# A change to a kernel

A Trainium2 kernel in Tile. Each change is traced through the code before it is run; then its result is given, and at the end why.

## The inputs

From the reference program:

~~~python
D_MODEL = 1024
BATCH = 1
SEQ = 512
DEPTH = 1
N_Q_HEADS = 16
N_KV_HEADS = 2
HEAD_DIM = 64
Q_PER_KV = N_Q_HEADS // N_KV_HEADS
WINDOW = 128
BLOCK = 128
ROPE_THETA = 500000.0
ROPE_DIM = HEAD_DIM // 4
ATTN_W = N_Q_HEADS * HEAD_DIM
KV_W = N_KV_HEADS * HEAD_DIM
CONV_CH = D_MODEL
CONV_WIDTH = 31
D_FF = 2816
PLE_DIM = 256
EPS = 1e-6
NEG_INF = -1e30
SPLIT_SIZES = (ATTN_W, KV_W, KV_W, 2 * CONV_CH, 2 * D_MODEL)
D_IN = sum(SPLIT_SIZES)
kernel_name = "hybrid_swa_sink_conformer_conv_macaron_ple"
_drawn_inputs = setup_inputs
def setup_inputs(seed: int = 0) -> dict:
    key = jax.random.key(seed)
    ks = jax.random.split(key, 32)
    def nrm(k, shape, scale):
        return jax.random.normal(k, shape, jnp.float32) * scale
    def gain(k, shape):
        return 1.0 + 0.05 * jax.random.normal(k, shape, jnp.float32)
    L = DEPTH
    return {
        "x": nrm(ks[0], (BATCH, SEQ, D_MODEL), 1.0),
        "p": nrm(ks[1], (DEPTH, BATCH, SEQ, PLE_DIM), 1.0),
        "ffn1_norm": gain(ks[2], (L, D_MODEL)),
        "ffn1_wgu": nrm(ks[3], (L, D_MODEL, 2 * D_FF), D_MODEL ** -0.5),
        "ffn1_wdown": nrm(ks[4], (L, D_FF, D_MODEL), D_FF ** -0.5),
        "mix_norm": gain(ks[5], (L, D_MODEL)),
        "w_in": nrm(ks[6], (L, D_MODEL, D_IN), D_MODEL ** -0.5),
        "q_norm": gain(ks[7], (L, HEAD_DIM)),
        "k_norm": gain(ks[8], (L, HEAD_DIM)),
        "sinks": nrm(ks[9], (L, N_Q_HEADS), 0.5),
        "attn_proj": nrm(ks[10], (L, ATTN_W, D_MODEL), ATTN_W ** -0.5),
        "dw_w": nrm(ks[11], (L, CONV_WIDTH, CONV_CH), CONV_WIDTH ** -0.5),
        "dw_b": nrm(ks[12], (L, CONV_CH), 0.02),
        "conv_ln_g": gain(ks[13], (L, CONV_CH)),
        "conv_ln_b": nrm(ks[14], (L, CONV_CH), 0.02),
        "conv_proj": nrm(ks[15], (L, CONV_CH, D_MODEL), CONV_CH ** -0.5),
        "w_out": nrm(ks[16], (L, D_MODEL, D_MODEL), D_MODEL ** -0.5),
        "ffn2_norm": gain(ks[17], (L, D_MODEL)),
        "ffn2_wgu": nrm(ks[18], (L, D_MODEL, 2 * D_FF), D_MODEL ** -0.5),
        "ffn2_wdown": nrm(ks[19], (L, D_FF, D_MODEL), D_FF ** -0.5),
        "ple_proj": nrm(ks[20], (L, PLE_DIM, D_MODEL), PLE_DIM ** -0.5),
        "ple_norm": gain(ks[21], (L, D_MODEL)),
        "ple_gate_norm": gain(ks[22], (L, D_MODEL)),
        "ple_gate_w": nrm(ks[23], (L, D_MODEL, D_MODEL), D_MODEL ** -0.5),
    }
def setup_inputs(seed=0):
    import zlib
    import numpy as np
    out = dict(_drawn_inputs(seed))
    spreads = {}
    factors = {'ffn1_norm': 2.785,
     'mix_norm': 2.999,
     'q_norm': 8.0,
     'k_norm': 8.0,
     'sinks': 59.437,
     'dw_b': 4.876,
     'conv_ln_g': 3.26,
     'conv_ln_b': 8.0,
     'ffn2_norm': 3.318,
     'ple_gate_norm': 53.808,
     'ple_norm': 8.0}
    for name, (base, spread) in spreads.items():
        noise = np.random.default_rng([zlib.crc32(name.encode()), seed]).standard_normal(out[name].shape)
        drawn = base * np.exp(spread * noise) if base else spread * noise
        out[name] = __import__('jax').numpy.asarray(drawn.astype(out[name].dtype))
    for name, factor in factors.items():
        out[name] = (out[name] * factor).astype(out[name].dtype)
    return out
~~~

## The kernel

This version passes the check below.

~~~python
from contextlib import ExitStack
import concourse.bass as bass
import concourse.tile as tile
from concourse import mybir
from concourse._compat import with_exitstack
from concourse.masks import make_identity
F32 = mybir.dt.float32
F32R = mybir.dt.float32r
I32 = mybir.dt.int32
AF = mybir.ActivationFunctionType
ALU = mybir.AluOpType
AX = mybir.AxisListType
P = 128
S = 512
NT = S // P
D = 1024
KD = D // P
FF = 2816
KF = FF // P
NH = 16
NKV = 2
HD = 64
NPAIR = NH // 2
W = 128
TAPS = 31
PAD = TAPS - 1
PLE = 256
KP = PLE // P
EPS = 1e-6
PIECE = 1024
ORDER = """
a0 K0 b0 a1 b1 Q0 A0 a2 a3 b2 A1 E0 V0 b3 A2 E1 Q1 V1 a4 A3 b4 E2 E3 a5 A4 E4
b5 V2 A5 V3 a6 E5 a7 b6 A6 V4 b7 g0 g1 A7 g2 g3 V5 h0 E6 g4 V6 g5 g6 E7 h1 V7
g7 p0 h2 p1 p2 L0 p3 p4 p5 p6 p7 h3 h4 h5 h6 h7
"""
@with_exitstack
def hybrid_layer(ctx: ExitStack, tc: tile.TileContext, a: dict, out: bass.AP):
    nc = tc.nc
    const = ctx.enter_context(tc.tile_pool(name="const", bufs=1))
    wraw = ctx.enter_context(tc.tile_pool(name="wraw", bufs=3))
    wspl = ctx.enter_context(tc.tile_pool(name="wspl", bufs=3))
    act = ctx.enter_context(tc.tile_pool(name="act", bufs=1))
    tmp = ctx.enter_context(tc.tile_pool(name="tmp", bufs=6))
    small = ctx.enter_context(tc.tile_pool(name="small", bufs=4))
    psum = ctx.enter_context(tc.tile_pool(name="psum", bufs=4, space=bass.MemoryType.PSUM))
    def ps_tile(name):
        return psum.tile([P, S], F32, tag="ps", name=name, bufs=8 - NPF)
    def pf_tile(name):
        return psum.tile([P, S], F32, tag="pf", name=name, bufs=NPF)
    def ftile(name):
        return act.tile([P, S], F32, tag="a", name=name, bufs=NBIG)
    def rtile(name):
        return act.tile([P, S], F32R, tag="a", name=name, bufs=NBIG)
    NBIG = 60
    NPF = 4
    def ttile(name):
        return tmp.tile([P, S], F32, tag="t", name=name)
    ident = const.tile([P, P], F32, name="ident")
    make_identity(nc, ident)
    ones = const.tile([P, P], F32, name="ones")
    nc.vector.memset(ones, 1.0)
    def cload(key, shape):
        t = const.tile(shape, F32, name=f"c_{key}")
        nc.sync.dma_start(t, a[key])
        return t
    def split_into(hi, lo, src, scale=None, eng=nc.vector):
        if scale is None:
            nc.scalar.activation(hi, src, AF.Copy)
            eng.tensor_tensor(lo, src, hi.bitcast(F32), op=ALU.subtract)
        else:
            nc.scalar.activation(hi, src, AF.Copy, scale=scale)
            nc.vector.scalar_tensor_tensor(
                lo, src, scale, hi.bitcast(F32), op0=ALU.mult, op1=ALU.subtract
            )
    def split(name, src, scale=None):
        hi, lo = rtile(f"{name}_h"), rtile(f"{name}_l")
        split_into(hi, lo, src, scale)
        return hi, lo
    def piece(src, eng=nc.vector):
        n = src.shape[1]
        raw = wraw.tile([P, PIECE], F32, tag="raw", name="raw")
        hi = wspl.tile([P, PIECE], F32R, tag="hi", name="whi")
        lo = wspl.tile([P, PIECE], F32R, tag="lo", name="wlo")
        nc.sync.dma_start(raw[:, 0:n], src)
        split_into(hi[:, 0:n], lo[:, 0:n], raw[:, 0:n], eng=eng)
        return hi, lo
    def mm3(ps, w, x, start, stop):
        nc.tensor.matmul(ps, w[1], x[0], start=start, stop=False)
        nc.tensor.matmul(ps, w[0], x[0], start=False, stop=False)
        nc.tensor.matmul(ps, w[0], x[1], start=False, stop=stop)
    def part(w, s):
        return w[0][:, s], w[1][:, s]
    def rsqrt(name, v, n):
        y = small.tile([P, n], F32, tag=f"y{n}", name=f"{name}_y", bufs=2 if n > 8 else 4)
        h = small.tile([P, n], F32, tag=f"h{n}", name=f"{name}_h", bufs=2)
        nc.vector.tensor_single_scalar(
            h.bitcast(I32), v.bitcast(I32), 1, op=ALU.logical_shift_right
        )
        nc.vector.tensor_scalar(
            y.bitcast(I32), h.bitcast(I32), -1, 0x5F3759DF, op0=ALU.mult, op1=ALU.add
        )
        nc.vector.tensor_scalar(h, v, -0.5, None, op0=ALU.mult)
        for _ in range(3):
            b = small.tile([P, n], F32, tag=f"b{n}", name=f"{name}_b", bufs=2)
            nc.vector.tensor_tensor(b, y, y, op=ALU.mult)
            nc.vector.tensor_tensor(b, b, h, op=ALU.mult)
            nc.vector.scalar_tensor_tensor(y, b, 1.5, y, op0=ALU.add, op1=ALU.mult)
        return y
    def colsum(name, acc):
        ps = ps_tile(f"{name}_cs")
        for t in range(NT):
            nc.tensor.matmul(
                ps[:, t : t + 1], acc[:, t * P : (t + 1) * P], ones[:, 0:1], start=True, stop=True
            )
        return ps[:, 0:NT]
    def mean_rstd(name, acc, n):
        ps = colsum(name, acc)
        v = small.tile([P, NT], F32, tag="v", name=f"{name}_v")
        nc.vector.tensor_scalar(v, ps, 1.0 / n, EPS, op0=ALU.mult, op1=ALU.add)
        return rsqrt(name, v, NT)
    def spread(name, r):
        dg = tmp.tile([P, NT, P], F32, tag="t", name=f"{name}_dg")
        nc.vector.tensor_tensor(
            dg,
            ident.unsqueeze(1).broadcast_to([P, NT, P]),
            r.unsqueeze(2).broadcast_to([P, NT, P]),
            op=ALU.mult,
        )
        ps = ps_tile(f"{name}_sp")
        nc.tensor.matmul(ps, ones, dg.rearrange("p t q -> p (t q)"), start=True, stop=True)
        rb = tmp.tile([P, S], F32, tag="rb", name=f"{name}_rb", bufs=3)
        nc.scalar.copy(rb, ps)
        return rb
    class SumSq:
        def __init__(self, name):
            self.name = name
            self.acc = tmp.tile([P, S], F32, tag="acc", name=f"{name}_acc", bufs=2)
            self.n = 0
        def add(self, v, on_act=False):
            to = self.acc if self.n == 0 else ttile(f"{self.name}_sq{self.n}")
            if on_act:
                nc.scalar.activation(to, v, AF.Square)
            else:
                nc.gpsimd.tensor_tensor(to, v, v, op=ALU.mult)
            if self.n:
                nc.gpsimd.tensor_tensor(self.acc, self.acc, to, op=ALU.add)
            self.n += 1
    g_all = const.tile([P, 8, KD], F32, name="g_all")
    nc.scalar.dma_start(g_all, a["gains"])
    g_ffn1, g_mix, g_ffn2, g_gate, g_ple, dwb, lng, lnb = (g_all[:, i] for i in range(8))
    xt = const.tile([P, KD, S], F32, name="xt")
    x = [xt[:, k] for k in range(KD)]
    h = []
    ss = SumSq("n1")
    first = None
    for k in range(KD):
        nc.sync.dma_start(x[k], a["xT"][k])
        if k % 4 == 0:
            first_raw = wraw.tile([P, PIECE], F32, tag="raw", name=f"rawf{k}")
            first_hi = wspl.tile([P, PIECE], F32R, tag="hi", name=f"whif{k}")
            first_lo = wspl.tile([P, PIECE], F32R, tag="lo", name=f"wlof{k}")
            first = (first or []) + [(first_hi, first_lo)]
        s = slice((k % 4) * 256, (k % 4) * 256 + 256)
        nc.sync.dma_start(first_raw[:, s], a["wgu1"][k // 4][:, s])
        split_into(first_hi[:, s], first_lo[:, s], first_raw[:, s])
        h.append(split(f"h1_{k}", x[k], g_ffn1[:, k : k + 1]))
        ss.add(x[k], on_act=True)
    masks = qcs = kcs = gqk = sinks = dww = None
    def consts():
        nonlocal masks, qcs, kcs, gqk, sinks, dww
        masks = cload("masks", [P, 2, 2 * W])
        cs = ttile("cs")[:, 0 : NT * 32].rearrange("p (t i d) -> p t i d", t=NT, i=2)
        nc.sync.dma_start(cs, a["cs"])
        gq = cload("gq", [P, HD])
        gk = cload("gk", [P, HD])
        sinks = cload("sinks", [P, NH])
        dww = cload("dww", [P, KD, TAPS])
        def table(name, g):
            tab = const.tile([P, NT, 2, 16], F32, name=name)
            for i, src, dst in ((0, 0, 0), (0, 8, 8), (1, 8, 0), (1, 0, 8)):
                nc.gpsimd.tensor_tensor(
                    tab[:, :, i, dst : dst + 8],
                    cs[:, :, i, dst : dst + 8],
                    g[:, src : src + 8].unsqueeze(1).broadcast_to([P, NT, 8]),
                    op=ALU.mult,
                )
            return tab
        qcs, kcs = table("qcs", gq), table("kcs", gk)
        gqk = const.tile([P, HD - 16], F32, name="gqk")
        nc.gpsimd.tensor_tensor(gqk, gq[:, 16:HD], gk[:, 16:HD], op=ALU.mult)
    def ffn(tag, wgu, wdown, h, ss, first, after):
        rb = None
        acts = []
        for i in range(KF):
            if i == 0 and first is not None:
                ws = first
            else:
                ws = [piece(wgu[2 * i + kh]) for kh in range(2)]
            pg, pu = pf_tile(f"{tag}_g{i}"), ps_tile(f"{tag}_u{i}")
            for k in range(KD):
                w = ws[k // 4]
                c = (k % 4) * 256
                for j, ps in enumerate((pg, pu)):
                    mm3(ps, part(w, slice(c + j * P, c + (j + 1) * P)), h[k], k == 0, k == KD - 1)
            if rb is None:
                r = mean_rstd(f"{tag}_n", ss.acc, D)
                rb = spread(f"{tag}_n", r)
            if i == 1 and first is not None:
                consts()
            g = ttile(f"{tag}_gs{i}")
            nc.vector.tensor_tensor(g, pg, rb, op=ALU.mult)
            nc.scalar.activation(g, g, AF.Silu)
            u = ttile(f"{tag}_us{i}")
            nc.vector.tensor_tensor(u, pu, rb, op=ALU.mult)
            nc.vector.tensor_tensor(u, u, g, op=ALU.mult)
            acts.append(split(f"{tag}_a{i}", u))
        for o in range(KD):
            ps = pf_tile(f"{tag}_d{o}")
            for k0 in range(0, KF, 8):
                kn = min(8, KF - k0)
                w = piece(wdown[o][:, k0 * P : (k0 + kn) * P])
                for k in range(k0, k0 + kn):
                    mm3(ps, part(w, slice((k - k0) * P, (k - k0 + 1) * P)), acts[k], k == 0, k == KF - 1)
            nc.vector.scalar_tensor_tensor(x[o], ps, 0.5, x[o], op0=ALU.mult, op1=ALU.add)
            after(o)
    def next_norm(tag, gain):
        h, ss = [], SumSq(f"{tag}_ss")
        def after(o):
            h.append(split(f"{tag}_h{o}", x[o], gain[:, o : o + 1]))
            ss.add(x[o])
        return h, ss, after
    h2, ss2, after = next_norm("mix", g_mix)
    ffn("f1", a["wgu1"], a["wd1"], h, ss, first, after)
    def proj(tag, w_piece, h, nk=KD, off=0, bank=None):
        ps = (bank or pf_tile)(tag)
        for k in range(nk):
            c = off + k * P
            mm3(ps, part(w_piece, slice(c, c + P)), h[k], k == 0, k == nk - 1)
        return ps
    us, ys, pas = [None] * KD, [None] * KD, [None] * KD
    def conv_in(c):
        pas[c] = proj(f"ca{c}", piece(a["wzc"][2 * c]), h2)
    def conv_gate(c):
        pb = proj(f"cb{c}", piece(a["wzc"][2 * c + 1]), h2)
        sg = ttile(f"sg{c}")
        nc.vector.tensor_tensor(sg, pb, rb2, op=ALU.mult)
        nc.scalar.activation(sg, sg, AF.Sigmoid)
        nc.gpsimd.tensor_tensor(sg, sg, rb2, op=ALU.mult)
        us[c] = ftile(f"u{c}")
        nc.vector.tensor_tensor(us[c], pas[c], sg, op=ALU.mult)
        with tc.high_priority(offset=-800):
            conv(c)
    def conv(c):
        u = us[c]
        ys[c] = y = ftile(f"y{c}")
        nc.vector.tensor_scalar(
            y, u, dww[:, c, PAD:TAPS], dwb[:, c : c + 1], op0=ALU.mult, op1=ALU.add
        )
        for d in range(1, TAPS):
            wk = dww[:, c, PAD - d : TAPS - d]
            yd, ud = y[:, d:S], u[:, 0 : S - d]
            if c in (0, 2, 4):
                t = tmp.tile([P, S], F32, tag="ct", name=f"ct{c}_{d}", bufs=2)[:, 0 : S - d]
                nc.scalar.activation(t, ud, AF.Copy, scale=wk)
                nc.gpsimd.tensor_tensor(yd, yd, t, op=ALU.add)
            else:
                nc.vector.scalar_tensor_tensor(yd, ud, wk, yd, op0=ALU.mult, op1=ALU.add)
    def heads_rsqrt(tag, zs, n, scale):
        v = small.tile([P, NT * n], F32, tag=f"hv{n}", name=f"{tag}_v", bufs=2)
        for t, z3 in enumerate(zs):
            sq = tmp.tile([P, n, HD], F32, tag="t", name=f"{tag}_sq{t}")
            nc.gpsimd.tensor_tensor(sq, z3, z3, op=ALU.mult)
            nc.vector.reduce_sum(v[:, t * n : (t + 1) * n], sq, axis=AX.X)
        c = 1.0 / scale**2
        nc.vector.tensor_scalar(v, v, c / HD, c * EPS, op0=ALU.mult, op1=ALU.add)
        r = rsqrt(tag, v, NT * n)
        return [r[:, t * n : (t + 1) * n] for t in range(NT)]
    def rope(tag, z3, n, tab, t):
        w = tmp.tile([P, n, 16], F32, tag="rope", name=f"{tag}_w", bufs=2)
        cos = tab[:, t, 0].unsqueeze(1).broadcast_to([P, n, 16])
        for d in (0, 8):
            sin = tab[:, t, 1, d : d + 8].unsqueeze(1).broadcast_to([P, n, 8])
            nc.gpsimd.tensor_tensor(w[:, :, d : d + 8], z3[:, :, 8 - d : 16 - d], sin, op=ALU.mult)
        nc.gpsimd.tensor_tensor(z3[:, :, 0:16], z3[:, :, 0:16], cos, op=ALU.mult)
        nc.gpsimd.tensor_tensor(z3[:, :, 0:16], z3[:, :, 0:16], w, op=ALU.add)
    def token_major(tag, pieces, kper, n):
        per = S // n
        banks = [pf_tile(f"{tag}b{b}") for b in range(NT // per)]
        pss = [banks[t % len(banks)][:, (t // len(banks)) * n :][:, 0:n] for t in range(NT)]
        ws = {}
        for t0 in range(0, NT, len(banks)):
            for i, src in enumerate(pieces):
                w = ws[i] = ws[i] if i in ws else piece(src)
                for kk in range(kper):
                    k = i * kper + kk
                    wk = part(w, slice(kk * n, (kk + 1) * n))
                    for t in range(t0, t0 + len(banks)):
                        xk = part(h2[k], slice(t * P, (t + 1) * P))
                        mm3(pss[t], xk, wk, k == 0, k == KD - 1)
        return pss
    kT = [rtile(f"kT{i}") for i in range(2)]
    vp = [act.tile([P, 2, 3, HD], F32R, tag="a", name=f"v{t}", bufs=NBIG) for t in range(NT)]
    def keys_values():
        pss = token_major("kv", [a["wkv"][i] for i in range(2)], 4, 2 * P)
        norm2()
        k3s = []
        for t in range(NT):
            z = ftile(f"zkv{t}")[:, 0 : 2 * P]
            nc.scalar.activation(z, pss[t], AF.Copy, scale=r2k[:, t : t + 1])
            nc.vector.memset(vp[t].bitcast(F32)[:, :, 1], 0.0)
            z4 = z.rearrange("p (b d) -> p b d", d=HD)
            split_into(vp[t][:, 0, 0::2], vp[t][:, 1, 0::2], z4[:, 2:4])
            k3s.append(z4[:, 0:2])
        rk = heads_rsqrt("k", k3s, NKV, 1.0)
        for t, k3 in enumerate(k3s):
            nc.vector.tensor_tensor(k3, k3, rk[t].unsqueeze(2).broadcast_to([P, NKV, HD]), op=ALU.mult)
            rest = k3[:, :, 16:HD]
            nc.gpsimd.tensor_tensor(rest, rest, gqk.unsqueeze(1).broadcast_to([P, NKV, HD - 16]), op=ALU.mult)
            rope(f"k{t}", k3, NKV, kcs, t)
            pt = ps_tile(f"kTp{t}")
            nc.tensor.transpose(pt[:, 0:P], k3.rearrange("p h d -> p (h d)"), ident)
            s = slice(t * P, (t + 1) * P)
            split_into(kT[0][:, s], kT[1][:, s], pt[:, 0:P])
    zq, rq = {}, {}
    def queries(g):
        pss = token_major(f"q{g}_", [a["wq"][4 * g + i] for i in range(4)], 2, S)
        for t in range(NT):
            z = zq[g, t] = ftile(f"zq{g}_{t}")
            nc.scalar.activation(z, pss[t], AF.Copy, scale=r2k[:, t : t + 1])
        z3s = [zq[g, t].rearrange("p (h d) -> p h d", d=HD) for t in range(NT)]
        rq[g] = heads_rsqrt(f"q{g}", z3s, 8, HD**-0.5)
        for t in range(NT):
            rope(f"q{g}_{t}", z3s[t], 8, qcs, t)
    oF = [ftile(f"oF{j}") for j in range(NPAIR)]
    state = {}
    def scores(g, t):
        pt = ps_tile(f"qTp{g}_{t}")
        for j in range(4):
            nc.tensor.transpose(pt[:, j * P : (j + 1) * P], zq[g, t][:, j * P : (j + 1) * P], ident)
        qT = split(f"qT{g}_{t}", pt)
        nk = W if t == 0 else 2 * W
        k0 = max(0, t - 1) * P
        s = [
            act.tile([P, 2, 2 * W], F32, tag="a", name=f"s{g}_{t}_{i}", bufs=NBIG) for i in range(4)
        ]
        m = small.tile([P, 8], F32, tag="m", name=f"m{g}_{t}")
        sk = small.tile([P, 8], F32, tag="sk", name=f"sk{g}_{t}")
        nc.gpsimd.tensor_copy(
            sk.rearrange("p (h j) -> p h j", h=2),
            sinks.rearrange("p (h j) -> p h j", h=2)[:, :, 4 * g : 4 * g + 4],
        )
        mask = masks[:, min(t, 1), 0:nk]
        for hh in range(2):
            rows = slice(hh * HD, (hh + 1) * HD)
            for jj in range(2):
                ps = ps_tile(f"sc{g}_{t}_{hh}_{jj}").rearrange("p (j k) -> p j k", j=2)
                i0 = hh * 2 + jj
                for jl in range(2):
                    j = 2 * jj + jl
                    q = [qT[i][rows, j * P : (j + 1) * P] for i in range(2)]
                    kk = [kT[i][rows, k0 : k0 + nk] for i in range(2)]
                    mm3(ps[:, jl, 0:nk], q, kk, True, True)
                    i = 2 * i0 + jl
                    nc.vector.tensor_tensor_reduce(
                        s[i0][:, jl, 0:nk], ps[:, jl, 0:nk], mask, rq[g][t][:, 2 * j + hh : 2 * j + hh + 1],
                        sk[:, i : i + 1], ALU.add, ALU.max, m[:, i : i + 1],
                    )
        state[g, t] = s, m, sk, nk
    def softmax(g, t):
        s, m, sk, nk = state[g, t]
        es = small.tile([P, 8], F32, tag="es", name=f"es{g}_{t}")
        nc.vector.tensor_tensor(es, sk, m, op=ALU.subtract)
        nc.scalar.activation(es, es, AF.Exp)
        nm = small.tile([P, 8], F32, tag="nm", name=f"nm{g}_{t}")
        nc.vector.tensor_scalar(nm, m, -1.0, None, op0=ALU.mult)
        den = small.tile([P, 8], F32, tag="den", name=f"den{g}_{t}")
        for i in range(8):
            si = s[i // 2][:, i % 2, 0:nk]
            nc.scalar.activation(si, si, AF.Exp, bias=nm[:, i : i + 1], accum_out=den[:, i : i + 1])
        nc.vector.tensor_tensor(den, den, es, op=ALU.add)
        nc.vector.reciprocal(den, den)
        for i in range(8):
            si = s[i // 2][:, i % 2, 0:nk]
            if i in (6, 7):
                nc.scalar.activation(si, si, AF.Copy, scale=den[:, i : i + 1])
            else:
                nc.gpsimd.tensor_scalar(si, si, den[:, i : i + 1], 1.0, op0=ALU.mult, op1=ALU.mult)
    def values(g, t):
        s, _, _, nk = state[g, t]
        k0 = max(0, t - 1) * P
        parts = []
        for hh in range(2):
            for c in range(nk // W):
                pt = ps_tile(f"pT{g}_{t}_{hh}_{c}")
                for j in range(4):
                    nc.tensor.transpose(
                        pt[:, j * P : (j + 1) * P],
                        s[hh * 2 + j // 2][:, j % 2, c * W : (c + 1) * W],
                        ident,
                    )
                parts.append((hh, c, split(f"p{g}_{t}_{hh}_{c}", pt)))
        po = ps_tile(f"o{g}_{t}")
        for n, (hh, c, pr) in enumerate(parts):
            v = vp[k0 // P + c]
            vv = [v[:, i, hh : hh + 2].rearrange("p a d -> p (a d)") for i in range(2)]
            mm3(po, vv, pr, n == 0, n == len(parts) - 1)
        for j in range(4):
            nc.scalar.copy(oF[4 * g + j][:, t * P : (t + 1) * P], po[:, j * P : (j + 1) * P])
    sga = [None] * KD
    def attn_gate(o):
        pg = proj(f"ga{o}", piece(a["wzg"][2 * o], eng=nc.gpsimd), h2)
        sg = sga[o] = ftile(f"sga{o}")
        nc.vector.tensor_tensor(sg, pg, rb2, op=ALU.mult)
        nc.scalar.activation(sg, sg, AF.Sigmoid)
    r2k = const.tile([P, NT], F32, name="r2k")
    rb2 = None
    def norm2():
        nonlocal rb2
        r2 = mean_rstd("mix_n", ss2.acc, D)
        nc.vector.tensor_copy(r2k, r2)
        rb2 = spread("mix_n", r2)
    oT, mas = [], [None] * KD
    def attn_proj(o):
        if o == 0:
            oT.extend(split(f"oT{j}", oF[j]) for j in range(NPAIR))
        pa = proj(f"ap{o}", piece(a["wap"][o]), oT)
        nc.vector.tensor_tensor(sga[o], pa, sga[o], op=ALU.mult)
        mas[o] = sga[o]
    sgb = [None] * KD
    def conv_out_gate(o):
        pg = proj(f"gb{o}", piece(a["wzg"][2 * o + 1], eng=nc.gpsimd), h2)
        sg = sgb[o] = ftile(f"sgb{o}")
        nc.vector.tensor_tensor(sg, pg, rb2, op=ALU.mult)
        nc.scalar.activation(sg, sg, AF.Sigmoid)
    cv = []
    def conv_norm():
        acc = tmp.tile([P, S], F32, tag="acc", name="ln_acc", bufs=2)
        for c in range(KD):
            if c == 1:
                nc.gpsimd.tensor_tensor(acc, ys[0], ys[1], op=ALU.add)
            elif c > 1:
                nc.gpsimd.tensor_tensor(acc, acc, ys[c], op=ALU.add)
        mu = small.tile([P, NT], F32, tag="mu", name="ln_mu")
        nc.vector.tensor_scalar(mu, colsum("ln_m", acc), 1.0 / D, None, op0=ALU.mult)
        mub = spread("ln_m", mu)
        ssl = SumSq("ln_v")
        for c in range(KD):
            nc.vector.tensor_tensor(ys[c], ys[c], mub, op=ALU.subtract)
            ssl.add(ys[c], on_act=True)
        rbl = spread("ln_v", mean_rstd("ln_v", ssl.acc, D))
        for c in range(KD):
            nc.vector.tensor_tensor(ys[c], ys[c], rbl, op=ALU.mult)
            nc.scalar.activation(
                ys[c], ys[c], AF.Silu, bias=lnb[:, c : c + 1], scale=lng[:, c : c + 1]
            )
            cv.append(split(f"cv{c}", ys[c]))
    steps = {
        "K": lambda n: keys_values(),
        "Q": queries,
        "a": conv_in,
        "b": conv_gate,
        "g": attn_gate,
        "p": attn_proj,
        "h": conv_out_gate,
        "L": lambda n: conv_norm(),
        "A": lambda n: scores(n // NT, n % NT),
        "E": lambda n: softmax(n // NT, n % NT),
        "V": lambda n: values(n // NT, n % NT),
    }
    for step in ORDER.split():
        steps[step[0]](int(step[1:]))
    mg = []
    for o in range(KD):
        pc = proj(f"cp{o}", piece(a["wcp"][o]), cv)
        nc.vector.tensor_tensor(sgb[o], pc, sgb[o], op=ALU.mult)
        nc.vector.tensor_tensor(mas[o], mas[o], sgb[o], op=ALU.add)
        mg.append(split(f"mg{o}", mas[o]))
    h3, ss3, after = next_norm("f2", g_ffn2)
    for o in range(KD):
        ps = proj(f"wo{o}", piece(a["wout"][o]), mg)
        nc.vector.tensor_tensor(x[o], ps, x[o], op=ALU.add)
        after(o)
    h4, ss4, after4 = next_norm("pg", g_gate)
    pin = []
    def after(o):
        after4(o)
        if o == KD - 3:
            for k in range(KP):
                t = ttile(f"pin{k}")
                nc.sync.dma_start(t, a["pT"][k])
                pin.append(split(f"pin{k}", t))
    ffn("f2", a["wgu2"], a["wd2"], h3, ss3, None, after)
    rb4 = None
    es = []
    sse = SumSq("ple")
    for i in range(2):
        w = piece(a["wple"][i])
        for j in range(4):
            ps = proj(f"e{4 * i + j}", w, pin, KP, j * KP * P, bank=(pf_tile, ps_tile)[j % 2])
            if i + j == 0:
                rb4 = spread("pg", mean_rstd("pg", ss4.acc, D))
            e = ftile(f"e{4 * i + j}")
            nc.scalar.copy(e, ps)
            es.append(e)
            sse.add(ps, on_act=True)
    rbe = spread("ple", mean_rstd("ple", sse.acc, D))
    for o in range(KD):
        nc.vector.scalar_tensor_tensor(
            es[o], es[o], g_ple[:, o : o + 1], rbe, op0=ALU.mult, op1=ALU.mult
        )
    for o in range(KD):
        ps = proj(f"pg{o}", piece(a["wgate"][o]), h4)
        gt = ttile(f"gt{o}")
        n = S // 2 if o == KD - 1 else S
        for c in range(0, S, n):
            v = slice(c, c + n)
            nc.vector.tensor_tensor(gt[:, v], ps[:, v], rb4[:, v], op=ALU.mult)
            nc.scalar.activation(gt[:, v], gt[:, v], AF.Sigmoid)
            nc.vector.tensor_tensor(gt[:, v], gt[:, v], es[o][:, v], op=ALU.mult)
            nc.vector.tensor_tensor(x[o][:, v], x[o][:, v], gt[:, v], op=ALU.add)
            nc.sync.dma_start(out[o][:, v], x[o][:, v])
def _layout(inputs):
    import numpy as np
    f = {k: np.asarray(v) for k, v in inputs.items()}
    def feat(v):
        return v.reshape(KD, P).T
    def kxn(w):
        kt, nt = w.shape[0] // P, w.shape[1] // P
        return w.reshape(kt, P, nt, P).transpose(2, 1, 0, 3).reshape(nt, P, kt * P)
    def wgu(w):
        v = w.reshape(2, 4, P, 2, KF, P)
        return v.transpose(4, 0, 2, 1, 3, 5).reshape(2 * KF, P, PIECE)
    order = [h for j in range(NPAIR) for h in (j, j + NPAIR)]
    win = f["w_in"][0]
    o = np.cumsum([0, NH * HD, NKV * HD, NKV * HD, 2 * D, 2 * D])
    wq = win[:, : o[1]].reshape(D, NH, HD)[:, order].reshape(4, 2, P, 2, S)
    wq = wq.transpose(3, 0, 2, 1, 4).reshape(8, P, PIECE)
    wkv = win[:, o[1] : o[3]].reshape(2, 4, P, 2 * P).transpose(0, 2, 1, 3).reshape(2, P, PIECE)
    def pairs(w):
        t = kxn(w)
        n = t.shape[0] // 2
        return t.reshape(2, n, *t.shape[1:]).transpose(1, 0, 2, 3).reshape(t.shape)
    wap = f["attn_proj"][0].reshape(NH, HD, D)[order].reshape(NH * HD, D)
    half = HD // 8
    inv = np.float32(500000.0) ** (-np.arange(0, 16, 2, dtype=np.float32) / np.float32(16))
    ang = np.arange(S, dtype=np.float32)[:, None] * inv[None, :].astype(np.float32)
    cos, sin = np.cos(ang), np.sin(ang)
    cs = np.stack([np.concatenate([cos, cos], 1), np.concatenate([-sin, sin], 1)], 1)
    cs = cs.astype(np.float32).reshape(NT, P, 2, 2 * half).transpose(1, 0, 2, 3)
    qi, kj = np.arange(W)[:, None], np.arange(2 * W)[None, :]
    delta = qi + W - kj
    band = np.where((delta >= 0) & (delta < W), 0.0, -1e30)
    head = np.where(qi - kj >= 0, 0.0, -1e30)
    masks = np.stack([head, band], 1).astype(np.float32)
    rows = lambda v: np.broadcast_to(v, (P, v.shape[-1]))
    gains = np.stack(
        [
            feat(f[k][0])
            for k in (
                "ffn1_norm", "mix_norm", "ffn2_norm", "ple_gate_norm",
                "ple_norm", "dw_b", "conv_ln_g", "conv_ln_b",
            )
        ],
        1,
    )
    arrays = {
        "xT": f["x"][0].T.reshape(KD, P, S),
        "pT": f["p"][0, 0].T.reshape(KP, P, S),
        "gains": gains,
        "wgu1": wgu(f["ffn1_wgu"][0]),
        "wd1": kxn(f["ffn1_wdown"][0]),
        "wgu2": wgu(f["ffn2_wgu"][0]),
        "wd2": kxn(f["ffn2_wdown"][0]),
        "wq": wq,
        "wkv": wkv,
        "wzc": pairs(win[:, o[3] : o[4]]),
        "wzg": pairs(win[:, o[4] : o[5]]),
        "gq": rows(f["q_norm"][0]),
        "gk": rows(f["k_norm"][0]),
        "sinks": rows(f["sinks"][0]),
        "wap": kxn(wap),
        "dww": f["dw_w"][0].T.reshape(KD, P, TAPS).transpose(1, 0, 2),
        "wcp": kxn(f["conv_proj"][0]),
        "wout": kxn(f["w_out"][0]),
        "wple": kxn(f["ple_proj"][0]).reshape(2, 4, P, KP * P).transpose(0, 2, 1, 3).reshape(2, P, PIECE),
        "wgate": kxn(f["ple_gate_w"][0]),
        "cs": cs,
        "masks": masks,
    }
    return {k: np.ascontiguousarray(v) for k, v in arrays.items()}
def kernel(**inputs):
    import numpy as np
    import concourse.bacc as bacc
    from concourse.bass_utils import run_bass_kernel_spmd as run
    arrays = _layout(inputs)
    nc = bacc.Bacc("TRN2", target_bir_lowering=False, num_devices=1)
    aps = {
        k: nc.dram_tensor(f"in_{k}", v.shape, mybir.dt.from_np(v.dtype), kind="ExternalInput").ap()
        for k, v in arrays.items()
    }
    out = nc.dram_tensor("out_T", (KD, P, S), F32, kind="ExternalOutput").ap()
    with tile.TileContext(nc, schedule_with_timeline_sim=True) as tc:
        hybrid_layer(tc, aps, out)
    r = run(nc, [{f"in_{k}": v for k, v in arrays.items()}], core_ids=[0])
    got = r.results[0]["out_T"]
    return np.ascontiguousarray(got.reshape(D, S).T).reshape(1, S, D)
~~~

## The check

Each version is built for the chip and then run in the instruction-level simulator with its race detector on. The run must end, and the outputs must be finite and agree with the reference within bounds. A version can fail by a data race, a semaphore race, a deadlock, NaN or inf, wrong values, a read of memory that it has not written, or a refusal by the build. The simulator fills memory that was never written with NaN and refuses most reads of bytes that still belong to an earlier tile. Tile gives a tile its slot at its first write; tiles of one tag take their slots in the order in which the code first writes them, while other ready work may be reordered; a deadlock over slots is found when the kernel is built.

## Change 1, to the kernel above

~~~diff
--- before.py
+++ after.py
@@ -44,15 +44,18 @@
     small = ctx.enter_context(tc.tile_pool(name="small", bufs=4))
     psum = ctx.enter_context(tc.tile_pool(name="psum", bufs=4, space=bass.MemoryType.PSUM))
     def ps_tile(name):
-        return psum.tile([P, S], F32, tag="ps", name=name, bufs=8 - NPF)
+        return psum.tile([P, S], F32, tag="ps", name=name, bufs=8 - NPF - NCV)
     def pf_tile(name):
         return psum.tile([P, S], F32, tag="pf", name=name, bufs=NPF)
+    def cv_tile(name):
+        return psum.tile([P, S], F32, tag="cv", name=name, bufs=NCV)
     def ftile(name):
         return act.tile([P, S], F32, tag="a", name=name, bufs=NBIG)
     def rtile(name):
         return act.tile([P, S], F32R, tag="a", name=name, bufs=NBIG)
     NBIG = 60
-    NPF = 4
+    NPF = 3
+    NCV = 1
     def ttile(name):
         return tmp.tile([P, S], F32, tag="t", name=name)
     ident = const.tile([P, P], F32, name="ident")
@@ -253,18 +256,22 @@
     def conv(c):
         u = us[c]
         ys[c] = y = ftile(f"y{c}")
+        own = c in (0, 2, 4)
+        acc = y if own else cv_tile(f"yc{c}")
         nc.vector.tensor_scalar(
-            y, u, dww[:, c, PAD:TAPS], dwb[:, c : c + 1], op0=ALU.mult, op1=ALU.add
+            acc, u, dww[:, c, PAD:TAPS], dwb[:, c : c + 1], op0=ALU.mult, op1=ALU.add
         )
         for d in range(1, TAPS):
             wk = dww[:, c, PAD - d : TAPS - d]
-            yd, ud = y[:, d:S], u[:, 0 : S - d]
-            if c in (0, 2, 4):
+            yd, ud = acc[:, d:S], u[:, 0 : S - d]
+            if own:
                 t = tmp.tile([P, S], F32, tag="ct", name=f"ct{c}_{d}", bufs=2)[:, 0 : S - d]
                 nc.scalar.activation(t, ud, AF.Copy, scale=wk)
                 nc.gpsimd.tensor_tensor(yd, yd, t, op=ALU.add)
             else:
                 nc.vector.scalar_tensor_tensor(yd, ud, wk, yd, op0=ALU.mult, op1=ALU.add)
+        if not own:
+            nc.scalar.copy(y, acc)
     def heads_rsqrt(tag, zs, n, scale):
         v = small.tile([P, NT * n], F32, tag=f"hv{n}", name=f"{tag}_v", bufs=2)
         for t, z3 in enumerate(zs):
~~~

### Trace

1. Hunks in order.
 - Hunk 1: tag `ps` goes from `8 - NPF` = 4 buffers to `8 - NPF - NCV` = 8-3-1 = 4. Tag `pf` goes from 4 to 3. New tag `cv` has 1 buffer through `cv_tile`, shape [128,512] F32, one 2 KiB bank. `NPF = 3`, `NCV = 1`.
 - Hunk 2: in `conv(c)`, `own = c in (0, 2, 4)`. For c = 1, 3, 5, 6, 7 the accumulator `acc` is a PSUM tile `yc{c}`, and the taps run on it. For the other channels `acc` is `y`.
 - Hunk 2, end: for the non-own channels, `nc.scalar.copy(y, acc)` moves the sum to SBUF.

2. PSUM space. 4 (`ps`) + 3 (`pf`) + 1 (`cv`) = 8 banks of 2 KiB, exactly the 16 KiB per partition. The sum fits. SBUF allocation is unchanged, since `y` is still one tile of tag `a`.

3. Names. `cv_tile` is a function and `cv` is a list defined later, so they do not collide. `NCV` is read when `ps_tile` is called, and the first call is inside `ffn`, after `NCV = 1` has been executed. `acc` in `conv` is local. Nothing here is unbound.

4. Operands of the taps. Is `nc.vector.scalar_tensor_tensor(yd, ud, wk, yd, ...)` legal with `yd` in PSUM? The tensor inputs are `ud` (SBUF, from `us[c]`) and `yd` (PSUM), so there is one PSUM input. The Trainium skill's PSUM page allows VectorE at most one tensor input from PSUM, and does not count pointer scalars. The output is F32, a 4-byte dtype, as that page requires for writes. The GpSimd branch is used only when `own`, where `acc` is `y` in SBUF, so GpSimd never meets PSUM.

5. Coverage and values. For c = 1, `tensor_scalar(acc, u, ...)` writes all 512 columns. d = 1 updates columns 1..511 from u[0..510]; d = 15 updates 15..511; d = 30 updates 30..511 from u[0..481]. `nc.scalar.copy(y, acc)` then writes all 512 columns of `y`. `conv_norm` reads `ys[c]`, which is that `y`. The arithmetic is the same sum in the same order, and no unwritten byte is read.

6. The `cv` slot. `yc1` is released after its copy, and `yc3` is first written after that. The copy needs a slot of `a` for `y` and nothing from a later conv. The chain yc1, yc3, yc5, yc6, yc7 therefore has no cycle of its own. The tile owns a whole bank, and the tracked dependencies order the ScalarE read after the VectorE writes.

7. Users of `pf`, now with 3 slots. In `ffn`, `pg` uses one at a time and the next can run ahead; the down projections use one each. With i = 0, then 1, then 21, each `pg` is consumed by `nc.vector.tensor_tensor(g, pg, rb, ...)`, which waits only on `rb`. `rb` comes through `ps` tiles, whose count is unchanged at 4. No cycle arises.

8. ORDER starts `a0 K0 b0 a1 b1 Q0`. `a0` keeps `pas[0]` in one `pf` slot until `b0`. `K0` calls `token_major("kv", ..., 4, 2 * P)`: n = 256, `per` = 2, `banks` = 4 // 2 = 2 tiles. That is 1 + 2 = 3, which just fits. `z` is read out with `r2k`, made by `norm2()` from `ps` tiles, so both banks free and `b0` can take its `pb`. `b0` then frees `pas[0]`. `a1 b1` needs 2.

9. Later pairs: `a2 a3 b2` holds pas[2], pas[3] and one `pb`, which is 3. `a4 ... b4` holds one plus one. `a6 ... a7 ... b6` holds 3. All of these fit, and each `pb` is consumed with `rb2` already available.

10. `Q0` calls `token_major("q0_", 4 pieces, 2, S)`: n = 512, `per = S // n` = 1, and `banks = [pf_tile(...) for b in range(NT // per)]` gives 4 tiles. With `bufs=NPF` = 3, can the fourth tile get a slot? The loop is `for t0 in range(0, 4, 4)`, a single round. Inside it, piece i = 0, kk = 0 (k = 0) writes t = 0, 1, 2, 3. The tiles b0, b1 and b2 take the three slots at k = 0. b3 is first written at k = 0, t = 3, and needs the release of b0, b1 or b2.

11. What releases b0? Its last accessor is `nc.scalar.activation(z, pss[t], AF.Copy, scale=r2k[:, t : t + 1])` for t = 0, which depends on the matmuls of all eight k, the last being k = 7 (`k == KD - 1`). b1 and b2 are alike.

12. Could reordering save it? The matmuls of t = 0, 1, 2 for k = 1..7 do not depend on b3, so ready ones may run ahead of the stalled k = 0, t = 3. They need weights, though. k = 0, 1 use piece 0; k = 2, 3 piece 1; k = 4, 5 piece 2; k = 6, 7 piece 3. Each piece takes one `hi` and one `lo` tile from `wspl`, with `bufs=3`.

13. Slots of `hi`: pieces 0, 1 and 2 fill all three. Piece 3's `whi` needs a release, and every piece is also read by its t = 3 matmuls, `mm3(pss[3], xk, wk, ...)`. Piece 0 is held by k = 0, 1 at t = 3; piece 1 by k = 2, 3 at t = 3; piece 2 by k = 4, 5 at t = 3. All of these write b3, which has no slot.

14. The cycle closes: b3's first write waits for a release of b0, b1 or b2; that waits for k = 6, 7 on that bank; those wait for piece 3; piece 3's `whi` waits for piece 0 (or 1, or 2); that waits for matmuls into b3. Earlier tiles of either tag can only reduce the free slots, so even the best schedule sticks. With four `pf` slots b3 gets its bank at k = 0, piece 0 frees after k = 1, and piece 3 can load. Change 1 takes away exactly that slot.

15. Another place: `bank=(pf_tile, ps_tile)[j % 2]` in the last section uses 3 + 4 banks with a single reader group per tile. The first `e` tile's copy does not wait on `rb4`. It has no cycle, and lies after the stall anyway.

16. Weighing. The convolution hunk itself holds up: legal operands, full coverage, an own bank. The reduction of `pf` to 3 meets a four-bank accumulation in `queries(0)`, and the three-deep weight pool prevents reordering from getting past it. It is certain on every schedule and should be found over slots while the kernel is built, before any value is computed. The forecast is a deadlock.

Verdict before the run: it deadlocks (chance of passing: 3 in 100).

### Result

The version deadlocked.

~~~text
DeadlockException: Deadlock detected!
Tile sk1_0_4280 (needed by I-4281, InstTensorCopy from kernel.py::355) is waiting for a slot of tag 'sk' of pool 'small' (bufs=4); all of that tag's slots are held by sk0_0_3258, sk0_1_3501, sk0_2_3677, sk0_3_4020.
Tile whi_3156 (needed by I-3159, InstActivation from kernel.py::71) is waiting for a slot of tag 'hi' of pool 'wspl' (bufs=3); all of that tag's slots are held by whi_3066, whi_3096, whi_3126.
Tile raw_3358 (needed by I-3361, InstDMACopy from kernel.py::87) is waiting for a slot of tag 'raw' (without tag= or offset=, a tile's tag is its name) of pool 'wraw' (bufs=3); all of that tag's slots are held by raw_3155, raw_3296, raw_3327.
Tile q0_b3_3064 (needed by I-3080, InstMatmult from kernel.py::91) is waiting for a slot of tag 'pf' of pool 'psum' (bufs=3); all of that tag's slots are held by q0_b0_3061, q0_b1_3062, q0_b2_3063.
If the tiles on a line above must be live at the same time, raise bufs= for their tag or give some of them another tag.
  line 609, in kernel: with tile.TileContext(nc, schedule_with_timeline_sim=True) as tc:
~~~

## Trying a fix

Step 14 found this cycle: `q0_b3_3064` waits in `pf` (bufs=3) behind `q0_b0` to `q0_b2`, while piece 3's `whi_3156` waits behind three `hi` tiles. `NPF = 3` set it off. The fourth `pf` bank must return; `ps` can give one up, so `cv` stays.

~~~diff
--- before.py
+++ after.py
@@ -55,5 +55,5 @@
         return act.tile([P, S], F32R, tag="a", name=name, bufs=NBIG)
     NBIG = 60
-    NPF = 3
+    NPF = 4
     NCV = 1
     def ttile(name):
~~~

All four `q0_` banks get slots, so piece 0 can be released and piece 3 loaded. The total is 4 + 3 + 1 = 8 banks. The new risk is `ps` at 3: the first `ffn` round needs `pu`, the column sum and the spread, at most three, and scores and values drain each bank before needing more. The later first write of `y` keeps its place in tag `a`. An unseen second fault is the remaining doubt. Chance of passing: 90 in 100.

The patched version passed the check.

The run confirms that three `ps` slots serve this kernel beside four `pf` and one `cv`, with the accumulators of c = 1, 3, 5, 6, 7 in PSUM; the patched version was not run on a chip. The patch cures the fault and gives up one `ps` bank, with whatever overlap that allowed. "The fourth `pf` bank must return" is too strong: a fourth slot in `wspl` is another place to break this cycle, but only if other SBUF tiles give up room for it; untried.

## Why change 1 failed

The rule comes from the message and the code: tiles that must be live together need as many slots as there are tiles, unless some can finish without the missing one. Before the change, four `pf` slots gave `queries(0)` its four banks, so piece 0 could be released after k = 1 and the three-deep `wspl` pool was enough.

On a chip. The build stops while the instructions are being ordered, so no program exists and nothing reaches a chip.

The trace in hindsight. The forecast of a deadlock was right. Steps 10 to 14 decided it and hold: four banks against three `pf` slots, and three `hi` slots that keep ready matmuls of the first three banks from reaching k = 7.

The result settles the doubt of step 12: reordering does not get past the stall. The patched version keeps the whole convolution hunk, and the accumulator in its one `cv` slot passes the check there, as steps 3 to 6 expected. It does so with 3 `ps` slots, one fewer than the failing version had. Step 8, that `a0`, K0 and the pairs before Q0 fit in three `pf` slots, agrees with the message, in which the `q0` banks hold all three. The pairs of step 9 come after Q0, and no run with `NPF = 3` got past it.

To carry over. When a change lowers the buffers of a PSUM tag to make room for a new one, find the largest group of that tag's tiles that are live together (here the four that accumulate in `token_major` with n = 512). If it is larger than the new count, check whether the other pools, here the weight pool, are deep enough for one of them to finish without the missing one.
